# A change to a kernel

A Trainium2 kernel in raw Bass. Each change is traced through the code before it is run; then its result is given, and at the end why.

## The inputs

From the reference program:

~~~python
D_MODEL = 1024
BATCH = 1
SEQ = 512
DEPTH = 2
CHUNK = 64
HEAD_DIM = 64
ATT_HEADS = 6
ATT_WIDTH = ATT_HEADS * HEAD_DIM
ATT_LEFT_CHUNKS = 8
ATT_BAND = (ATT_LEFT_CHUNKS + 1) * CHUNK
REL_CLIP = 128
CONV_WIDTH = D_MODEL // 4
CONV_KERNEL = 31
RET_HEADS = 6
RET_WIDTH = RET_HEADS * HEAD_DIM
D_MIX = ATT_WIDTH + CONV_WIDTH + RET_WIDTH
D_IN = 3 * ATT_WIDTH + 2 * CONV_WIDTH + 4 * RET_WIDTH
SPLITS = (ATT_WIDTH, 2 * ATT_WIDTH, 3 * ATT_WIDTH,
          3 * ATT_WIDTH + 2 * CONV_WIDTH,
          3 * ATT_WIDTH + 2 * CONV_WIDTH + RET_WIDTH,
          3 * ATT_WIDTH + 2 * CONV_WIDTH + 2 * RET_WIDTH,
          3 * ATT_WIDTH + 2 * CONV_WIDTH + 3 * RET_WIDTH)
D_FF = 4 * D_MODEL
ROPE_BASE = 10000.0
EPS = 1e-6
NEG_INF = -1e30
DEPTH_2 = 1
ATTN_PATTERNS = ((128, 1), (512, 4), (2048, 16))
N_PATTERNS = 3
HEADS_PER_PATTERN = 4
N_ATTN_HEADS = N_PATTERNS * HEADS_PER_PATTERN
ATTN_WIDTH = N_ATTN_HEADS * HEAD_DIM
Q_BLOCK = 128
REL_BUCKETS = 32
def setup_inputs(seed=0):
    out = dict(first_inputs(seed))
    for name, value in second_inputs(seed + 1).items():
        if name != "x":
            out[name + "_2"] = value
    return out
def setup_inputs(seed=0):
    import zlib
    import numpy as np
    out = dict(_drawn_inputs(seed))
    spreads = {}
    factors = {'norm_mlp_pre': 3.026,
     'norm_mlp_post': 3.213,
     'conv_ln_g': 3.414,
     'conv_ln_b': 3.704,
     'ffn1_norm_2': 8.0,
     'mix_norm_2': 8.0,
     'ssm_a_re_2': 64.0,
     'ssm_a_im_2': 58.008,
     'ssm_log_dt_2': 64.0,
     'ssm_b_re_2': 64.0,
     'ssm_b_im_2': 64.0,
     'ssm_c_re_2': 64.0,
     'ssm_c_im_2': 64.0,
     'rel_table_2': 2.776,
     'mem_norm_2': 8.0,
     'ffn2_norm_2': 24.754,
     'final_norm_2': 8.006}
    for name, (base, spread) in spreads.items():
        noise = np.random.default_rng([zlib.crc32(name.encode()), seed]).standard_normal(out[name].shape)
        drawn = base * np.exp(spread * noise) if base else spread * noise
        out[name] = __import__('jax').numpy.asarray(drawn.astype(out[name].dtype))
    for name, factor in factors.items():
        out[name] = (out[name] * factor).astype(out[name].dtype)
    return out
~~~

## The kernel

This version passes the check below. Parts that the changes do not touch are left out, as marked.

~~~python
from contextlib import ExitStack
import concourse.bass as bass
import numpy as np
from concourse import mybir
F32 = mybir.dt.float32
F32R = mybir.dt.float32r
I32 = mybir.dt.int32
ALU = mybir.AluOpType
ACT = mybir.ActivationFunctionType
AX_X = mybir.AxisListType.X
P = 128
SEQ = 512
TOKT = SEQ // P
DM = 1024
KD = DM // P
DEPTH = 2
HD = 64
# ... lines 18 to 24 left out
CHUNK = 64
REL_CLIP = 128
D_FF = 4096
EPS = 1e-6
MASKED = -1e30
# ... lines 30 to 55 left out
    def __init__(self, rows, cols, w, kt, kind, src="", group=None, narrow=False):
        self.rows, self.cols, self.w, self.kt, self.kind, self.src = rows, cols, w, kt, kind, src
# ... lines 58 to 77 left out
        b.last = b.group is None or n + 1 == len(pieces) or pieces[n + 1].group != b.group
# ... lines 79 to 82 left out
        b.bank = 0 if b.narrow else 2 * (b.g % 2)
# ... lines 84 to 127 left out
    for half in range(2):
# ... lines 129 to 183 left out
def build(nc, ins, outs):
# ... lines 185 to 189 left out
    with ExitStack() as ctx:
        def at(name, shape, dt, kb):
            return nc.alloc_sbuf_tensor_at(name, shape, dt, offset=BASE + int(kb * 1024))
# ... lines 193 to 198 left out
        x_sb = at("x_sb", [P, KD, SEQ], F32, 48)
        h_hi = at("h_hi", [P, KD, SEQ], F32R, 64)
        h_lo = at("h_lo", [P, KD, SEQ], F32R, 80)
        FZ = 96
        OZ = FZ + 88
        out_sb = at("out_sb", [P, KD, SEQ], F32, OZ)
        CZ = OZ + 16
        fixed = at("fixed", [P, 4 * P], F32, CZ)
        ident, ones, head_ones, swap = [fixed[:, P * i:P * i + P] for i in range(4)]
        rs = at("rs", [P, SEQ], F32, CZ + 2)
# ... lines 209 to 246 left out
        bank = [ctx.enter_context(nc.psum_tensor(f"gemm{i}", [P, SEQ], F32)) for i in range(4)]
        s_ps = [ctx.enter_context(nc.psum_tensor(f"score{i}", [P, SEQ], F32)) for i in range(2)]
        t_ps = ctx.enter_context(nc.psum_tensor("turned", [P, SEQ], F32))
        o_ps = ctx.enter_context(nc.psum_tensor("mixed", [P, SEQ], F32))
# ... lines 251 to 262 left out
        S = {n: sem(n) for n in names}
# ... lines 264 to 266 left out
        def load_block(sp, b, t=ONCE):
# ... lines 268 to 301 left out
        def round_half(act, n, m):
# ... lines 303 to 306 left out
            act.activation(half_of(w_hi, b, m), half_of(w_raw, b, m),
                           ACT.Copy).then_inc(S["w_rounded"] if m else S["half_rounded"], 1)
        def rest_half(dve, n, m, halves):
# ... lines 310 to 312 left out
            else:
                dve.wait_ge(S["half_rounded"], halves)
            dve.tensor_tensor(half_of(w_lo, b, m), half_of(w_raw, b, m), half_of(w_hi, b, m).bitcast(F32),
                              ALU.subtract).then_inc(S["w_rest"] if m else S["half_rest"], 1)
        def product(pe, b, hi, lo, t=ONCE, ready=None, k0=None, width=SEQ, tokens=None, between=None, halfway=None, tile_ready=None, each=None):
# ... lines 318 to 321 left out
            for m in range(b.tiles):
                if b.first and b.need[m]:
                    pe.wait_ge(S["g_free"], t.t(b.need[m]))
                for k in range(b.kt):
# ... lines 326 to 339 left out
                    for j, (lhs, rhs) in enumerate(trio):
                        mm = pe.matmul(dst, lhs, rhs, start=b.first and k == 0 and j == 0,
# ... lines 342 to 344 left out
                    if each and k < b.kt - 1:
                        each(m, k)
                mm.then_inc(S["units"], 1)
                if each:
                    each(m, b.kt - 1)
# ... lines 350 to 353 left out
        def partial(pe, b, hi, lo, ks, ready=None):
# ... lines 355 to 357 left out
            for k in ks:
                if ready is not None:
                    pe.wait_ge(S["h_ready"], ready + k + 1)
                for m in range(b.tiles):
                    if k == 0 and b.need[m]:
                        pe.wait_ge(S["g_free"], b.need[m])
                    c = slice(m * P, (m + 1) * P)
                    dst = bank[b.bank + m][:]
                    pe.matmul(dst, wh[:, k, c], hi[:, k, :], start=k == 0, stop=False)
                    pe.matmul(dst, wh[:, k, c], lo[:, k, :], start=False, stop=False)
                    mm = pe.matmul(dst, wl[:, k, c], hi[:, k, :], start=False, stop=k == b.kt - 1)
                    if k == b.kt - 1:
                        mm.then_inc(S["units"], 1)
        def tile_of(b, m, width=SEQ):
            if b.kind == "feat":
                return bank[b.bank + m][:, 0:width]
            return bank[b.bank + m // 2][:, (m % 2) * 256:(m % 2) * 256 + b.w]
        def norm_squares(act, i, src, sq, wait=None, tiles=range(KD)):
            for k in tiles:
                if wait is not None:
                    act.wait_ge(wait[0], wait[1] + k + 1)
                act.activation(sq[:, k, :], src[:, k, :], ACT.Square).then_inc(S["squares"], 1)
        def norm_add(pe, i, sq, k, n=SEQ):
            pe.wait_ge(S["squares"], KD * (i - 1) + k + 1)
            mm = pe.matmul(o_ps[:, 0:n], ones[:], sq[:, k, :], start=k == 0, stop=k == KD - 1)
# ... lines 383 to 388 stand in the diff
            base = added_by(i) - (KD - 2)
            for k in range(1, stop):
                pool.wait_ge(S["squares"], KD * (i - 1) + k + 1)
                if k > 1:
                    pool.wait_ge(S["sq_added"], base + k - 1)
                pool.tensor_tensor(sq[:, 0, :], sq[:, 0, :], sq[:, k, :], ALU.add).then_inc(S["sq_added"], 1)
        def added_total(pe, i, sq):
            pe.wait_ge(S["sq_added"], added_by(i))
            pe.matmul(o_ps[:], ones[:], sq[:, 0, :], start=True, stop=False)
            norm_add(pe, i, sq, KD - 1)
        def norm_turn(pe, lay):
            pe.wait_ge(S["rs_ready"], 1 + 4 * lay)
            for q in range(TOKT):
                mm = pe.matmul(o_ps[:, q:q + 1], rs[0:1, P * q:P * q + P], ones[0:1, 0:1], start=True, stop=True)
            mm.then_inc(S["norm_turned"], 1)
        def log_and_exp(act):
            act.preload_act_table_set("natural_log_exp_and_others")
        def norm_rooted(act, i, n=SEQ):
            act.wait_ge(S["norm_sum"], i)
            act.activation(rs[:, 0:n], o_ps[:, 0:n], ACT.Ln, scale=1.0 / DM, bias=eps_c[:, 0:1]).then_inc(S["norm_log"], 1)
# ... lines 409 to 418 stand in the diff
        def norm_turned(dve, lay):
            dve.wait_ge(S["norm_turned"], lay + 1)
            dve.tensor_scalar(inverse, o_ps[:, 0:TOKT], 1.0, None, ALU.mult).then_inc(S["norm_inv"], 1)
        def norm_scale(dve, i, k, src, dst, gain, n=SEQ):
            if k == 0:
                dve.wait_ge(S["rs_ready"], i)
            dve.scalar_tensor_tensor(out=dst[:, k, :], in0=src[:, k, :], scalar=gain[:, k:k + 1], in1=rs[:, 0:n],
                                     op0=ALU.mult, op1=ALU.mult).then_inc(S["normed"], 1)
        def split_hi(act, j, src, wait_sem, wait_base, hi=h_hi, tiles=range(KD)):
            for k in tiles:
                act.wait_ge(wait_sem, wait_base + k + 1)
                act.activation(hi[:, k, :], src[:, k, :], ACT.Copy).then_inc(S["norm_hi"], 1)
        def pre_norm_dve(dve, i, j, gain, n=SEQ, src=x_sb, tmp=out_sb, hi=h_hi, lo=h_lo, tiles=range(KD + 1)):
# ... lines 432 to 438 left out
        def raw_hi(act, k, gain):
            act.activation(h_hi[:, k, :], x_sb[:, k, :], ACT.Copy, scale=gain[:, k:k + 1]).then_inc(S["norm_hi"], 1)
        def raw_rest(dve, j, k, gain):
            dve.wait_ge(S["norm_hi"], KD * j + k + 1)
            dve.scalar_tensor_tensor(out=h_lo[:, k, :], in0=x_sb[:, k, :], scalar=gain[:, k:k + 1],
                                     in1=h_hi[:, k, :].bitcast(F32), op0=ALU.mult,
                                     op1=ALU.subtract).then_inc(S["h_ready"], 1)
        def add_square(dve, i, k, sq):
            base = added_by(i) - (KD - 2)
            dve.wait_ge(S["squares"], KD * (i - 1) + k + 1)
            if k > 1:
                dve.wait_ge(S["sq_added"], base + k - 1)
            dve.tensor_tensor(sq[:, 0, :], sq[:, 0, :], sq[:, k, :], ALU.add).then_inc(S["sq_added"], 1)
        HALF = SEQ // 2
        def first_tile(dve, i, gain, normed, p):
            for c, root, value, scaled, added in (
                    (slice(0, HALF), S["rs_half"], p + 1, S["scaled_half"], S["x_half"]),
                    (slice(HALF, SEQ), S["rs_ready"], i, S["normed"], S["x_done"])):
# ... lines 457 to 460 left out
                dve.tensor_tensor(x_sb[:, 0, c], x_sb[:, 0, c], out_sb[:, 0, c], ALU.add).then_inc(added, 1)
            dve.wait_ge(S["x_half"], p + 1)
        def post_norm_dve(dve, i, gain, normed, j, next_gain, sq, p, copied=None):
            for k in range(KD):
# ... lines 465 to 472 left out
                dve.tensor_tensor(x_sb[:, k, :], x_sb[:, k, :], out_sb[:, k, :], ALU.add).then_inc(S["x_done"], 1)
# ... lines 474 to 476 left out
        def split_x(act, i, sq, gain, wait, tiles=range(KD)):
            for k in tiles:
                act.wait_ge(wait[0], wait[1] + k + 1)
                raw_hi(act, k, gain)
                act.activation(sq[:, k, :], x_sb[:, k, :], ACT.Square).then_inc(S["squares"], 1)
# ... lines 482 to 485 left out
        def opening(pe, pair, i, sq, ready, order=OPENING, turned=None):
            held = []
            for n, at in enumerate(order):
# ... lines 489 to 493 left out
                else:
# ... lines 495 to 512 left out
                    for b in held:
                        wh = view(w_hi, b)
                        for m in range(b.tiles):
                            mm = pe.matmul(bank[b.bank + m][:], wh[:, k, m * P:(m + 1) * P], h_lo[:, k, :],
# ... lines 517 to 547 left out
        W_OUT = 13
        UP = [17, 33]
# ... lines 550 to 650 left out
        def layer_tensor(pe, lay):
# ... lines 652 to 654 left out
            def layer_norm_mean(j):
                mat, tiles, _ = LN[j]
                for q, m in enumerate(tiles):
                    mm = pe.matmul(t_ps[:], mat[:], out_sb[:, m, :], start=q == 0, stop=q == len(tiles) - 1)
                mm.then_inc(S["ln_mean"], 1)
            def layer_norm_var(j):
                mat, tiles, _ = LN[j]
                pe.wait_ge(S["ln_sq_s"], cnt("ln_sq_s", sum(len(LN[q][1]) for q in range(j + 1))))
                for q, m in enumerate(tiles):
                    mm = pe.matmul(t_ps[:], mat[:], sq_tile(m), start=q == 0, stop=q == len(tiles) - 1)
# ... lines 665 to 677 left out
            def turn(s):
# ... lines 679 to 684 left out
                for j in range(q + 1):
                    mm = pe.transpose(t_ps[:, P * j:P * j + P], probs[:, s % 4, P * j:P * j + P], ident[:])
                mm.then_inc(S["turned_ps"], 1)
            def mix_two(s):
# ... lines 689 to 692 left out
                for j in range(q + 1):
                    for e in range(2):
                        mm = pe.matmul(o_ps[HD * e:HD * e + HD, P * q:P * q + P], value(HD * (h + e), j),
# ... lines 696 to 754 left out
            def pair_var(j):
                pe.wait_ge(S["ln_sq_s"], cnt("ln_sq_s", 2 + j))
                for q in range(TOKT):
                    mm = pe.matmul(t_ps[:, 2 * q:2 * q + 2], sq_tile(4 + j)[:, P * q:P * q + P],
                                   head_ones[:, 0:P:HD], start=True, stop=True)
                mm.then_inc(S["ln_var"], 1)
            def pair_spread(j):
                pe.wait_ge(S["ret_inv"], cnt("ret_inv", j))
                for q in range(TOKT):
                    for head in range(2):
                        one = pair_inverse[:, 2 * q + head:2 * q + head + 1].broadcast_to([P, HD])
                        mm = pe.matmul(t_ps[HD * head:HD * head + HD, P * q:P * q + P], one, ident[:],
# ... lines 767 to 794 left out
            first, second = plan1[W_OUT], plan1[W_OUT + 1]
# ... lines 796 to 814 left out
            for half in range(2):
                first = plan1[UP[half]]
# ... lines 817 to 863 left out
        def layer_scalar(act, lay):
# ... lines 865 to 885 left out
            def layer_norm_root(j):
                act.wait_ge(S["ln_var"], cnt("ln_var", j + 1))
                to, src = (pair_inverse, t_ps[:, 0:2 * TOKT]) if j else (conv_rs, t_ps[:])
# ... lines 889 to 897 left out
            def exponents(i):
                if i < N_ATT:
                    q = att_steps[i][1]
                    act.wait_ge(S["maxed"], cnt("maxed", i + 1))
                    act.activation(probs[:, i % 4, 0:P * (q + 1)], probs[:, i % 4, 0:P * (q + 1)], ACT.Exp,
                                   bias=tiny[:, i % 4:i % 4 + 1],
                                   accum_out=tiny[:, 4 + i % 4:5 + i % 4]).then_inc(S["exped"], 1)
            def softmax(i):
# ... lines 906 to 915 left out
                if i >= 3 and (i - 2) % (2 * TOKT) == 0:
                    pair = (i - 2) // (2 * TOKT)
# ... lines 918 to 955 left out
            for q in range(2):
                act.wait_ge(S["ln_done"], cnt("ln_done", q + 1))
                act.activation(out_sb[:, 3 + q, :], out_sb[:, 3 + q, :], ACT.Silu, scale=ln_g[:, q:q + 1],
                               bias=ln_b[:, q:q + 1]).then_inc(S["act_own"], 1)
# ... lines 960 to 990 left out
                    act.activation(sq_f[:, k, :], tile_of(b, m), ACT.Square).then_inc(S["squares"], 1)
# ... lines 992 to 1010 left out
            first, second = plan1[UP[0]:UP[0] + 2]
# ... lines 1012 to 1045 left out
        def layer_vector(dve, lay, step):
# ... lines 1047 to 1195 left out
            dve.wait_ge(S["rs_ready"], N0 + 2)
            def activated(b, i, t, half):
# ... lines 1198 to 1203 left out
                for m in range(2):
                    at_tile = i * 4 + (2 * j + m)
                    dve.wait_ge(S["f_hi_s"], cnt("f_hi_s", 16 * half + i * 4 + (2 * j + m + 1)))
                    dve.tensor_tensor(f_lo[:, at_tile, :], tt[:, 2 * j + m, :],
                                      f_hi[:, at_tile, :].bitcast(F32), ALU.subtract).then_inc(S["f_ready"], 1)
            first, second = plan1[UP[0]:UP[0] + 2]
# ... lines 1210 to 1225 left out
            for b in plan1[DOWN[1]:DOWN[1] + 8]:
                ending = b.i == DOWN[1] + 7
                if b.last:
                    for m in range(2):
                        k = (b.i - DOWN[1]) // 2 * 2 + m
                        dve.wait_ge(S["units"], b.u0 + m + 1)
                        dve.tensor_tensor(out_sb[:, k, :], out_sb[:, k, :], tile_of(b, m),
# ... lines 1233 to 1247 left out
        v2 = at("v2", [P, TOKT, A2], F32, FZ + 48)
# ... lines 1249 to 1266 left out
        z_sin = at("z_sin", [P, 2, 2, SEQ], F32, 56)
        sp_ = at("state_par", [P, 24, STILES], F32, CZ + 5.5)
        t5a = at("t5a", [P, SLOTS, MEM], F32, FZ + 60)
# ... lines 1270 to 1276 stand in the diff
        low = at("low", [P, SEQ], F32, FZ + 86)
        rden = at("rden", [P, SEQ], F32, FZ + 88)
        ya = at("ya", [P, 2, SEQ], F32, FZ + 90)
# ... lines 1280 to 1288 left out
        keep1 = [rs[:], spare_bc[:]]
        keep2 = [rs[:], spare_x[:, 0, :], spare_x[:, 1, :], spare_end[:]]
        glu_b_t = [rs[:], spare_end[:]]
# ... lines 1292 to 1310 left out
        gains2 = {n: par2[:, 8 * i:8 * i + 8] for i, n in enumerate(("ffn1", "mem", "mix", "ffn2", "final"))}
        a_re, a_im, log_dt = (par2[:, 40 + 16 * i:56 + 16 * i] for i in range(3))
        ssm_d = par2[:, 88:92]
        names2 = ["mem_in", "bc_in", "time_in", "mat_zero", "mats", "turns_a", "turns_s", "fract", "fract_low", "phased",
                  "trig_s", "rotated", "summed", "scanned", "z_sin_s", "z_cos_s", "real_s", "x_kept_s", "x_back", "coef_a",
                  "coef_t", "bbar_s", "turned_b", "bt_s", "values_turned", "values_kept", "bu_ps", "bu_read", "state_s", "y_ps", "y_read", "y_s", "gelu_s",
# ... lines 1317 to 1323 stand in the diff
        n_proj = AT2["gate2"] - first_q
        slot_at = {}
        for s in range(STILES):
            slot_at[divmod((s * 2 * n_proj + STILES // 2) // STILES, 2)] = s
        def slot_of(b, m):
            half, left = divmod(m + 1, b.tiles // 2)
            return slot_at.get((b.i - first_q, half - 1)) if left == 0 else None
        flat_values = rs
# ... lines 1332 to 1356 left out
            h, g, i = steps2[s]
            return (P * (i - 1), 2 * P) if g == 0 and i else (P * i, P)
        def bias_of(s):
            h, g, i = steps2[s]
# ... lines 1361 to 1366 stand in the diff
                    for b in plan2[start:start + body]:
                        load_block(sp, b, Turn(i, dn=body))
            load_loop(0, 11, 2)
            load_loop(AT2["ffn1_down"], 4, 4)
# ... lines 1371 to 1380 left out
            sp.dma_start(x_kept, x_sb[:]).then_inc(S["x_kept_s"], 16)
# ... lines 1382 to 1397 left out
                    sp.wait_ge(S["y_s"], 4)
                    sp.dma_start(t5a[:], A["t5_near"]).then_inc(S["t5_in"], 16)
                    sp.dma_start(t5b[:], A["t5_far"]).then_inc(S["t5_in"], 16)
            for b in plan2[AT2["gate0"] + 3:AT2["ffn2_up"]]:
# ... lines 1402 to 1409 stand in the diff
        MIX_TILES = [range(0, 3), range(3, 5), range(5, KD)]
        def third_tensor(pe):
            cnt = counts(DEPTH)
            N0 = 1 + 4 * DEPTH
            def ffn(name, g_base, i0, sq, ready, order=OPENING):
# ... lines 1415 to 1419 left out
                for i in range(2):
                    for b in plan2[down:down + 8]:
                        product(pe, b, g_hi, g_lo, Turn(i, dn=8, du=16, dt=4),
                                tile_ready=(S["g2_s"], g_base) if i == 0 and b.i < down + 4 else None)
# ... lines 1424 to 1428 left out
            for b in plan2[AT2["mk"]:AT2["u"]]:
                def norm_total(m):
                    if b.i == AT2["mk"] and m == 0:
                        added_total(pe, N0 + 2, x2_sq)
# ... lines 1433 to 1437 left out
            def turn_values(n):
# ... lines 1439 to 1443 left out
                for i in range(TOKT):
                    mm = pe.transpose(t_ps[:, P * i:P * i + P], flat_values[:, P * i:P * i + P], ident[:])
                mm.then_inc(S["values_turned"], 1)
                values[0] = n + 1
            def turn_b(s):
# ... lines 1449 to 1454 left out
                for j in range(2):
                    mm = pe.transpose(t_ps[:, P * j:P * j + P], b_mat[:, s % 4, j, :], ident[:])
                mm.then_inc(S["turned_b"], 1)
            def scan_in(s):
# ... lines 1459 to 1461 left out
                for j in range(2):
                    mm = pe.matmul(s_ps[j][:], b_turned[:, s % 2, P * j:P * j + P], u_sb[:, s // 4, :],
                                   start=True, stop=True)
                mm.then_inc(S["bu_ps"], 1)
            def scan_out(s):
# ... lines 1467 to 1470 left out
                for j in range(2):
                    mm = pe.matmul(o_ps[:], c_mat[:, s % 4, j, :], state[:, s % 2, j, :],
                                   start=s % 4 == 0 and j == 0, stop=s % 4 == 3 and j == 1)
                mm.then_inc(S["y_ps"], 1)
# ... lines 1475 to 1493 left out
            def score_free(n):
# ... lines 1495 to 1498 left out
                elif n >= 2:
                    pe.wait_ge(S["s2_exp"], n - 1)
# ... lines 1501 to 1505 left out
            def scores2(s):
                h, g, i = steps2[s]
                t, r = 2 * g + h // 2, slice(HD * (h % 2), HD * (h % 2) + HD)
# ... lines 1509 to 1513 left out
            def turn2(n):
# ... lines 1515 to 1517 left out
                else:
                    pe.wait_ge(S["s2_exp"], n + 1)
                if n:
                    pe.wait_ge(S["s2_turn"], n)
                else:
                    pe.wait_ge(S["bt_s"], STILES)
                for j in range(size // P):
                    mm = pe.transpose(t_ps[:, P * j:P * j + P], row2[:, n % 3, P * j:P * j + P], ident[:])
                mm.then_inc(S["s2_turn_ps"], 1)
            def mix_x(n):
                h, i = xsteps[n]
                pe.wait_ge(S["s2_turn"], n + 1)
# ... lines 1530 to 1536 left out
                for j in range(MEMT):
                    mm = pe.matmul(mix2_bank[h % 2][:, P * i:P * i + P], mv[:, j, P * h:P * h + P],
                                   row2_t[:, n % 2, P * j:P * j + P], start=j == 0, stop=j == MEMT - 1)
                mm.then_inc(S["s2_mix"], 1)
            def mix_two(s):
                h, g, i = steps2[s]
# ... lines 1543 to 1549 stand in the diff
                    else:
# ... lines 1551 to 1569 stand in the diff
                        if n < NX:
                            scores_x(n + e)
                        elif n < N_ALL:
                            scores2(n + e - NX)
# ... lines 1574 to 1594 left out
                else:
                    if j == 0:
                        pe.wait_ge(S["rest2"], 10)
                    product(pe, b, ya_hi, ya_lo)
# ... lines 1599 to 1605 stand in the diff
            def silu_by_root(base):
                with pool.Fori(0, 11) as i:
                    for m in range(2):
                        pool.wait_ge(S["silu"], base + i * 2 + (m + 1))
                        pool.tensor_tensor(swi[:, m, :], swi[:, m, :], rs[:], ALU.mult).then_inc(S["silu_r"], 1)
# ... lines 1611 to 1619 left out
            def mats(s):
# ... lines 1621 to 1624 left out
                for q in range(2):
                    r = slice(SSM_N * q, SSM_N * q + SSM_N)
                    c = slice(32 * b + 16 * q, 32 * b + 16 * q + 16)
                    f = slice(SSM_G * s, SSM_G * s + SSM_G)
# ... lines 1629 to 1631 left out
            def whole_turns(s):
                if s >= 2:
                    pool.wait_ge(S["fract"], s - 1)
                to = phase[:, s % 2, :]
                pool.tensor_scalar(to, time_t[:], sp_[:, 9, s:s + 1], MAGIC, ALU.mult,
                                   ALU.add).then_inc(S["turns_a"], 1)
                pool.wait_ge(S["turns_a"], s + 1)
                pool.tensor_scalar(to, to, MAGIC, None, ALU.subtract).then_inc(S["turns_s"], 1)
# ... lines 1640 to 1669 left out
            for a in range(HEAD_PAIRS):
                first, over, _ = sums_of(a, 0)
                if a:
                    pool.wait_ge(S["s2_mix"], N_ALL)
# ... lines 1674 to 1681 left out
                for g in range(PATTERNS):
                    to, den, m = sums_of(a, g)
                    pool.wait_ge(S["weigh"], PATTERNS * a + g + 1)
                    step(pool.tensor_tensor(den, den, m, ALU.mult))
                    step(pool.tensor_tensor(to, to, m, ALU.mult))
                    if g:
                        step(pool.tensor_tensor(over, over, den, ALU.add))
                        step(pool.tensor_tensor(first, first, to, ALU.add))
# ... lines 1690 to 1692 left out
            for q in range(4):
                pool.wait_ge(spill[q], spill_base[q] + 32)
            pool.dma_start(x_sb[:], x_kept).then_inc(S["x_back"], 16)
# ... lines 1696 to 1701 stand in the diff
            J0 = 3 * DEPTH
            def evacuate(b, dst, func=ACT.Copy, scale=1.0, width=SEQ, m0=0):
                for m in range(b.tiles):
                    act.wait_ge(S["units"], b.u0 + (m + 1 if b.kind == "feat" else m // 2 * 2 + 2))
                    act.activation(dst(m), tile_of(b, m, width), func, scale=scale).then_inc(S["g_free"], 1)
            def ffn(name, i0):
# ... lines 1708 to 1713 left out
                def round_gated(b, i, t):
                    for m in range(2):
                        act.wait_ge(S["g_free"], t.t(b.t0 + m + 1))
                        act.activation(g_hi[:, i * 2 + m, :], swi[:, 2 + m, :], ACT.Copy).then_inc(S["g2_hi"], 1)
                first, second = plan2[up:up + 2]
                open_act(act, i0, first)
                gate(first, 0, ONCE)
                round_gated(second, 0, ONCE)
                round_block(act, second.n + 2)
                with act.Fori(1, 11) as i:
                    t = Turn(i, dn=2, du=4, dt=4)
                    gate(first, i, t)
                    round_block(act, first.n + 2, t)
# ... lines 1727 to 1729 left out
                def down_pair(i):
                    for q in range(2):
                        for b in plan2[down + 4 * q:down + 4 * q + 4]:
# ... lines 1733 to 1735 left out
                            if name == "ffn2" and b.i == down + 4 * q + 1 and k >= 0:
                                norm_squares(act, N0 + 4, x_sb, out_sb, wait=(S["g_free"], summed), tiles=(k, k + 1))
                            if name == "ffn1" and b.i == down + 4 * q + 1 and k >= 0:
                                act.wait_ge(S["h_ready"], cnt("h_ready", 2 * KD))
                                norm_squares(act, N0 + 2, x_sb, x2_sq, wait=(S["g_free"], summed), tiles=(k, k + 1))
# ... lines 1741 to 1750 left out
            norm_squares(act, N0 + 2, x_sb, x2_sq, wait=(S["g_free"], plan2[AT2["ffn1_down"]].t0), tiles=(KD - 2, KD - 1))
# ... lines 1752 to 1768 left out
            act.activation(sp_[:, 7, :], sp_[:, 5, :], ACT.Sin, scale=-1.0,
                           bias=quarter[:, 0:1]).then_inc(S["coef_a"], 1)
# ... lines 1771 to 1782 left out
            def copy_b(s):
# ... lines 1784 to 1786 left out
                act.activation(b_turned[:, s % 2, :], t_ps[:, 0:2 * P], ACT.Copy).then_inc(S["bt_s"], 1)
# ... lines 1788 to 1790 left out
            for b in plan2[AT2["q"]:AT2["gate2"]]:
                for m in range(b.tiles):
# ... lines 1793 to 1796 left out
                    if n is not None:
                        c = 256 + P * n
                        act.wait_ge(S["values_turned"], n + 1)
                        act.activation(v2[:, :, c:c + P], t_ps[:].rearrange("p (i f) -> p i f", i=TOKT),
                                       ACT.Copy).then_inc(S["values_kept"], 1)
                    act.wait_ge(S["units"], b.u0 + (m + 1 if b.kind == "feat" else m // 2 * 2 + 2))
                    src = tile_of(b, m)
                    if b.i < AT2["v"]:
                        to, t = (q2, 2 * (b.i - AT2["q"]) + m) if b.i < AT2["k"] else (k2, 2 * (b.i - AT2["k"]) + m)
# ... lines 1806 to 1822 left out
                    act.activation(dst, src, ACT.Copy).then_inc(S["g_free"], 1)
# ... lines 1824 to 1832 left out
            def copy_turned(n):
                size = MEM if n < NX else keys_of(n - NX)[1]
                act.wait_ge(S["s2_turn_ps"], n + 1)
                if n >= 2:
                    act.wait_ge(S["s2_mix"], n - 1)
                act.activation(row2_t[:, n % 2, 0:size], t_ps[:, 0:size], ACT.Copy).then_inc(S["s2_turn"], 1)
            def copy_mixed(group):
                a, g = divmod(group, PATTERNS)
                act.wait_ge(S["s2_mix"], NX + GROUP * (group + 1))
# ... lines 1842 to 1844 left out
                for dst, src in zip(sums_of(a, g), (mix2_bank[0], mix2_bank[1], bank[3])):
# ... lines 1846 to 1848 left out
                    act.activation(d, s_, ACT.Copy).then_inc(S["s2_out"], 1)
# ... lines 1850 to 1854 left out
            def exponent2(n):
                act.wait_ge(S["s2_max"], n + 1)
                if n < NX:
                    act.activation(row2[:, n % 3, :], s_ps[n % 2][:, 0:MEM], ACT.Exp, scale=P ** -0.5,
                                   bias=peak[:, N2 + n:N2 + n + 1],
                                   accum_out=peak[:, 64 + n % 2:65 + n % 2]).then_inc(S["s2_exp"], 1)
                else:
# ... lines 1862 to 1868 stand in the diff
                if n == N_ALL:
                    act.wait_ge(S["s2_ps"], N_ALL)
                    for q in range(4):
                        act.wait_ge(spill[q], spill_base[q] + 32)
                    for j, t in enumerate((1, 3, 5)):
# ... lines 1874 to 1879 left out
                if left == 0 and 1 <= group <= XH:
                    h = group - 1
                    act.wait_ge(S["s2_mix"], TOKT * (h + 1))
                    act.activation(yx[:, h, :], mix2_bank[h % 2][:], ACT.Copy).then_inc(S["yx_s"], 1)
# ... lines 1884 to 1888 left out
                if YS_AT <= n < YS_AT + 4:
                    act.wait_ge(S["s2_mix"], NX)
                    act.activation(ys_hi[:, n - YS_AT, :], u_sb[:, n - YS_AT, :],
                                   ACT.Copy).then_inc(S["ys_hi_s"], 1)
            for b in plan2[AT2["gate2"]:AT2["branch"]]:
                for m in range(2):
# ... lines 1895 to 1910 left out
                    act.activation(dst, tile_of(b, m), ACT.Copy).then_inc(S["g_free"], 1)
# ... lines 1912 to 1923 left out
            def merged_hi(tiles):
                for t in tiles:
                    act.wait_ge(S["merged"], t + 1)
                    act.activation(mg_hi[t], total[t], ACT.Copy).then_inc(S["mg_hi_s"], 1)
            for (kind, j), b in branches:
                if (kind, j) == ("b", 0):
                    act.wait_ge(S["s2_mix"], N_ALL)
                    act.wait_ge(S["yx_s"], XH)
                    for k in range(4):
                        act.activation(yx_hi[:, k, :], yx[:, k, :], ACT.Copy).then_inc(S["y_hi_s"], 1)
                if kind == "b":
                    act.wait_ge(S["g_free"], b.t0)
                    for m in range(2):
# ... lines 1937 to 1939 left out
                        act.activation(glu_b_t[m], tile_of(b, m), ACT.Sigmoid if j else ACT.Copy).then_inc(S["g_free"], 1)
# ... lines 1941 to 1953 left out
                if (kind, j) == ("a", 1):
                    act.wait_ge(S["ya_s"], HEAD_PAIRS)
                    for k in range(2):
                        act.activation(ya_hi[:, k, :], ya[:, k, :], ACT.Copy).then_inc(S["y_hi_s"], 1)
# ... lines 1958 to 1967 left out
            merged_hi(range(6, KD))
            for b in plan2[AT2["w_out2"]:AT2["ffn2_up"]]:
                k = 2 * (b.i - AT2["w_out2"])
# ... lines 1971 to 1978 stand in the diff
            cnt = counts(DEPTH)
            def ffn(name, g_base, i0):
                up, down = AT2[name + "_up"], AT2[name + "_down"]
                def by_root(b, i, t):
                    dve.wait_ge(S["g_free"], t.t(b.t0))
                    for m in range(2):
                        dve.wait_ge(S["units"], t.u(b.u0 + m + 1))
                        dve.tensor_tensor(swi[:, m, :], tile_of(b, m), rs[:], ALU.mult).then_inc(S["g_free"], 1)
                def gated(b, i, t):
# ... lines 1988 to 1991 left out
                    for m in range(2):
                        dve.wait_ge(S["g2_hi"], g_base + i * 2 + (m + 1))
                        dve.tensor_tensor(g_lo[:, i * 2 + m, :], swi[:, 2 + m, :], g_hi[:, i * 2 + m, :].bitcast(F32),
                                          ALU.subtract).then_inc(S["g2_s"], 1)
                def mem_scaled():
                    pre_norm_dve(dve, N0 + 1, J0 + 1, gains2["mem"], MEM, mem_sb, mem_t, m_hi, m_lo)
                first, second = plan2[up:up + 2]
                rest_block(dve, first.n + 2)
                dve.wait_ge(S["rs_ready"], i0)
                by_root(first, 0, ONCE)
                gated(second, 0, ONCE)
                rest_block(dve, second.n + 2)
                with dve.Fori(1, 11) as i:
                    t = Turn(i, dn=2, du=4, dt=4)
                    by_root(first, i, t)
                    rest_block(dve, first.n + 2, t)
                    gated(second, i, t)
                    rest_block(dve, second.n + 2, t)
                def down_pair(i):
                    for q in range(2):
                        for b in plan2[down + 4 * q:down + 4 * q + 4]:
                            t = Turn(i, dn=8, du=16, dt=4)
                            if b.last:
# ... lines 2015 to 2083 left out
            def phase_step(s, part):
                if s == STILES:
                    return
                to = trig[:, s % 2, 1, :]
# ... lines 2088 to 2172 left out
            def combined(a):
                first, over, _ = sums_of(a, 0)
# ... lines 2175 to 2294 left out
            for b in plan2[AT2["w_out2"]:AT2["ffn2_up"]]:
                for m in range(2):
                    k = 2 * (b.i - AT2["w_out2"]) + m
                    dve.wait_ge(S["units"], b.u0 + m + 1)
                    dve.tensor_tensor(x_sb[:, k, :], x_sb[:, k, :], tile_of(b, m), ALU.add).then_inc(S["g_free"], 1)
# ... lines 2300 to 2309 stand in the diff
                begin_sync(sp)
                for lay in range(DEPTH):
                    layer_sync(sp, lay)
                third_sync(sp)
            @block.tensor
            def _(pe):
                begin_tensor(pe)
                for lay in range(DEPTH):
# ... lines 2318 to 2320 left out
            def _(pool):
                for lay in range(DEPTH):
# ... lines 2323 to 2325 left out
            def _(act):
                begin_scalar(act)
                for lay in range(DEPTH):
# ... lines 2329 to 2331 left out
            def _(dve):
# ... lines 2333 to 2338 left out
                for lay in range(DEPTH):
                    layer_vector(dve, lay, step)
                third_vector(dve, step)
def packed(plan, *mats):
    mats = dict(mats)
    out = np.zeros((len(plan), P, WSIZE), np.float32)
    for n, b in enumerate(plan):
        a = mats[b.src][b.rows:b.rows + b.kt * P, b.cols:b.cols + b.w]
# ... lines 2347 to 2363 left out
def constants():
    half = HD // 2
# ... lines 2366 to 2389 left out
def laid_out(a):
# ... lines 2391 to 2403 left out
    bias = a["attn_rel_bias"][:, :, np.clip(SEQ - P + p - c, -REL_CLIP, REL_CLIP) + REL_CLIP]
    bias = np.where((p < CHUNK) & (c >= SEQ - CHUNK), np.float32(MASKED), bias)
# ... lines 2406 to 2436 left out
~~~

## The check

Each version is built for the chip and then run in the instruction-level simulator with its race detector on. The run must end, and the outputs must be finite and agree with the reference within bounds. A version can fail by a data race, a semaphore race, a deadlock, NaN or inf, wrong values, a read of memory that it has not written, or a refusal by the build. The simulator fills memory that was never written with NaN and refuses most reads of bytes that still belong to an earlier tile. The race detector takes semaphore waits and drains, with what follows from them, as order. Queue order serves between TensorE's matmuls and transposes, except in the row-tile case below; on another engine it does not order a compute instruction's write after an earlier compute instruction's read, whatever the distance. It also counts as data races, when nothing orders them, two engines on one PSUM bank and 32-partition quadrant, reads included; two matmuls from different row tiles of one tiling mode into one bank and quadrant; and two Pool instructions in which different Q7 cores both read or both write the same 16 partitions, the cores being counted from each operand's start partition. A wait on an engine's compute instruction covers its earlier compute instructions. Most reads of SBUF or PSUM bytes last written under another tensor's name are refused, padding included.

## Change 1, to the kernel above

~~~diff
--- before.py
+++ after.py
@@ -383,6 +383,7 @@
             if k == KD - 1:
                 mm.then_inc(S["norm_sum"], 1)
         MEM_NORM = 2 + 4 * DEPTH
+        LAST_NORM = 5 + 4 * DEPTH
         def added_by(i):
             return (KD - 2) * (i if i < MEM_NORM else i - 1)
         def squares_added(pool, i, sq, stop=KD - 1):
@@ -409,10 +410,15 @@
             act.wait_ge(S["norm_log"], i)
             act.activation(rs[:, 0:n], rs[:, 0:n], ACT.Exp, scale=-0.5).then_inc(S["rs_ready"], 1)
         def root_in_halves(act, i, p):
-            act.wait_ge(S["norm_sum"], i)
+            if i == LAST_NORM:
+                act.wait_ge(S["sum_half"], 1)
+            else:
+                act.wait_ge(S["norm_sum"], i)
             act.activation(rs[:, 0:HALF], o_ps[:, 0:HALF], ACT.Ln, scale=1.0 / DM, bias=eps_c[:, 0:1]).then_inc(S["log_half"], 1)
             act.wait_ge(S["log_half"], p + 1)
             act.activation(rs[:, 0:HALF], rs[:, 0:HALF], ACT.Exp, scale=-0.5).then_inc(S["rs_half"], 1)
+            if i == LAST_NORM:
+                act.wait_ge(S["norm_sum"], i)
             act.activation(rs[:, HALF:SEQ], o_ps[:, HALF:SEQ], ACT.Ln, scale=1.0 / DM, bias=eps_c[:, 0:1]).then_inc(S["norm_log"], 1)
             act.wait_ge(S["norm_log"], i)
             act.activation(rs[:, HALF:SEQ], rs[:, HALF:SEQ], ACT.Exp, scale=-0.5).then_inc(S["rs_ready"], 1)
@@ -1270,7 +1276,7 @@
         t5b = at("t5b", [P, 2, SLOTS, P], F32, FZ + 64)
         row2 = at("row2", [P, 3, MEM], F32, FZ + 68)
         row2_t = at("row2_t", [P, 2, MEM], F32, FZ + 71)
-        peak = at("peak", [P, 80], F32, FZ + 73)
+        peak = at("peak", [P, 80 + 48], F32, FZ + 73)
         mix2_bank = [o_ps, bank[2]]
         pv = at("pv", [P, 2, PATTERNS, SEQ], F32, 48)
         mb = at("mb", [P, 2 * PATTERNS, SEQ], F32, FZ + 74)
@@ -1317,7 +1323,7 @@
                   "t5_in", "s2_ps", "s2_bias", "s2_max", "s2_exp", "s2_prob", "s2_turn_ps", "s2_turn", "s2_mix", "s2_out",
                   "low_s", "weigh", "lowest", "pool_own", "pv_sum", "ya_s", "yx_s", "ys_hi_s", "y_hi_s", "rest2", "merged", "mg_hi_s", "mg_s",
                   "spill0", "spill1", "spill2", "spill3", "gates_in", "gate_n_in", "sig", "glu_mul",
-                  "g2_hi", "g2_s", "final_s", "stored"]
+                  "g2_hi", "g2_s", "sum_half", "gained", "final_s", "final_p", "stored"]
         S.update({n: sem(n) for n in names2})
         n_up, n_down = F2T, F2T - 2
         first_q = AT2["q"]
@@ -1361,6 +1367,8 @@
             if g == 0:
                 return t5a[:, h, :] if i else t5a[:, h, P:2 * P]
             return t5b[:, g - 1, h, :]
+        FINAL_PAIRS = (0, 4, 2, 6)
+        POOL_PAIR = 4
         def third_sync(sp):
             def load_loop(start, turns, body):
                 with sp.Fori(0, turns) as i:
@@ -1402,8 +1410,11 @@
                 load_block(sp, b)
             load_loop(AT2["ffn2_up"], 11, 2)
             load_loop(AT2["ffn2_down"], 4, 4)
-            for k in range(0, KD, 2):
-                sp.wait_ge(S["final_s"], k + 2)
+            for n, k in enumerate(FINAL_PAIRS):
+                if k == POOL_PAIR:
+                    sp.wait_ge(S["final_p"], 2)
+                else:
+                    sp.wait_ge(S["final_s"], (6, 8)[n // 2] if n else 4)
                 sp.dma_start(outs[0].rearrange("(k p) t -> p k t", p=P)[:, k:k + 2],
                              out_sb[:, k:k + 2, :]).then_inc(S["stored"], 16)
             sp.wait_ge(S["stored"], KD // 2 * 16)
@@ -1543,7 +1554,6 @@
                 n = NX + s
                 k0, size = keys_of(s)
                 group = s // GROUP
-                pe.wait_ge(S["s2_turn"], n + 2)
                 if i == 0:
                     if group:
                         pe.wait_ge(S["s2_out"], 3 * group)
@@ -1551,19 +1561,21 @@
                         pe.wait_ge(S["yx_s"], XH)
                 c = slice(P * i, P * i + P)
                 halves = [slice(HD * e, HD * e + HD) for e in range(2)]
+                pe.wait_ge(S["s2_exp"], n + 2)
+                for to, first in ((bank[3], s), (mix2_bank[1], 80 + s)):
+                    for e in range(2):
+                        pe.matmul(to[halves[e], c], peak[:, first + e:first + e + 1].broadcast_to([P, HD]), ident[:],
+                                  start=True, stop=True)
+                pe.wait_ge(S["s2_turn"], n + 2)
                 for j in range(size // P):
                     last = j == size // P - 1
                     kt = k0 // P + j
                     for e in range(2):
                         f = 2 * P * g + HD * (h + e)
-                        pe.matmul(mix2_bank[0][halves[e], c], v2[:, kt, f:f + HD], row2_t[:, (n + e) % 2, P * j:P * j + P],
-                                  start=j == 0, stop=last)
-                    for e in range(2):
-                        pe.matmul(mix2_bank[1][halves[e], c], ones[:, 0:HD], row2_t[:, (n + e) % 2, P * j:P * j + P],
-                                  start=j == 0, stop=last)
-                for e in range(2):
-                    pe.matmul(bank[3][halves[e], c], peak[:, s + e:s + e + 1].broadcast_to([P, HD]), ident[:],
-                              start=True, stop=True).then_inc(S["s2_mix"], 1)
+                        mm = pe.matmul(mix2_bank[0][halves[e], c], v2[:, kt, f:f + HD],
+                                       row2_t[:, (n + e) % 2, P * j:P * j + P], start=j == 0, stop=last)
+                        if last:
+                            mm.then_inc(S["s2_mix"], 1)
             def attend2(n):
                 if n % 2 == 0:
                     for e in range(2):
@@ -1599,7 +1611,11 @@
             for b in plan2[AT2["w_out2"]:AT2["ffn2_up"]]:
                 product(pe, b, mg_hi, mg_lo, tile_ready=(S["mg_s"], 0) if b.i == AT2["w_out2"] else None)
             ffn("ffn2", F2T, N0 + 3, mix_sq, cnt("h_ready", 3 * KD), FIRST_OPENING)
-            added_total(pe, N0 + 4, out_sb)
+            pe.wait_ge(S["sq_added"], added_by(N0 + 4))
+            for half, signal in ((slice(0, HALF), "sum_half"), (slice(HALF, SEQ), "norm_sum")):
+                pe.matmul(o_ps[:, half], ones[:], out_sb[:, 0, half], start=True, stop=False)
+                pe.wait_ge(S["squares"], KD * (N0 + 4))
+                pe.matmul(o_ps[:, half], ones[:], out_sb[:, KD - 1, half], start=False, stop=True).then_inc(S[signal], 1)
         def third_gpsimd(pool):
             cnt = counts(DEPTH)
             N0 = 1 + 4 * DEPTH
@@ -1696,6 +1712,10 @@
             squares_added(pool, N0 + 3, mix_sq)
             silu_by_root(F2T)
             squares_added(pool, N0 + 4, out_sb)
+            pool.wait_ge(S["gained"], 2)
+            pool.wait_ge(S["rs_ready"], N0 + 4)
+            for k in (POOL_PAIR, POOL_PAIR + 1):
+                pool.tensor_tensor(out_sb[:, k, :], x_sb[:, k, :], rs[:], ALU.mult).then_inc(S["final_p"], 1)
         def third_scalar(act):
             cnt = counts(DEPTH)
             N0 = 1 + 4 * DEPTH
@@ -1862,7 +1882,8 @@
                     s = n - NX
                     size = keys_of(s)[1]
                     act.activation(row2[:, n % 3, 0:size], row2[:, n % 3, 0:size], ACT.Exp,
-                                   bias=peak[:, s:s + 1]).then_inc(S["s2_exp"], 1)
+                                   bias=peak[:, s:s + 1],
+                                   accum_out=peak[:, 80 + s:81 + s]).then_inc(S["s2_exp"], 1)
             def softmax2(n):
                 if 2 <= n <= N_ALL + 1:
                     copy_turned(n - 2)
@@ -1971,8 +1992,11 @@
                 split_x(act, N0 + 3, mix_sq, gains2["ffn2"], (S["g_free"], plan2[AT2["w_out2"]].t0), tiles=(k, k + 1))
                 round_block(act, b.n + 2)
             ffn("ffn2", N0 + 3)
+            act.wait_ge(S["squares"], KD * (N0 + 3) + KD - 2)
+            for k in (POOL_PAIR, POOL_PAIR + 1):
+                act.activation(x_sb[:, k, :], x_sb[:, k, :], ACT.Copy, scale=gains2["final"][:, k:k + 1]).then_inc(S["gained"], 1)
             norm_squares(act, N0 + 4, x_sb, out_sb, wait=(S["g_free"], plan2[AT2["ffn2_down"]].t0), tiles=(KD - 2, KD - 1))
-            norm_rooted(act, N0 + 4)
+            root_in_halves(act, N0 + 4, 2 * DEPTH)
         def third_vector(dve, step):
             N0 = 1 + 4 * DEPTH
             J0 = 3 * DEPTH
@@ -2300,10 +2324,18 @@
                     raw_rest(dve, J0 + 3, k, gains2["ffn2"])
                 rest_block(dve, b.n + 2)
             ffn("ffn2", F2T, N0 + 3)
+            def final(k, c):
+                dve.scalar_tensor_tensor(out=out_sb[:, k, c], in0=x_sb[:, k, c], scalar=gains2["final"][:, k:k + 1],
+                                         in1=rs[:, c], op0=ALU.mult, op1=ALU.mult).then_inc(S["final_s"], 1)
+            dve.wait_ge(S["rs_half"], 2 * DEPTH + 1)
+            for k in (0, 1):
+                final(k, slice(0, HALF))
             dve.wait_ge(S["rs_ready"], N0 + 4)
-            for k in range(KD):
-                dve.scalar_tensor_tensor(out=out_sb[:, k, :], in0=x_sb[:, k, :], scalar=gains2["final"][:, k:k + 1],
-                                         in1=rs[:], op0=ALU.mult, op1=ALU.mult).then_inc(S["final_s"], 1)
+            for k in (0, 1):
+                final(k, slice(HALF, SEQ))
+            for pair in FINAL_PAIRS[2:]:
+                for k in (pair, pair + 1):
+                    final(k, slice(0, SEQ))
         with nc.Block() as block:
             @block.sync
             def _(sp):
~~~

### Trace

1. The hunks, in order.
- `LAST_NORM = 5 + 4 * DEPTH` = 13 is added.
- `root_in_halves`: for i = 13 the first half waits on `sum_half`, and `norm_sum` is waited on only before the second half. Touches `o_ps`, `rs`.
- `peak` grows from 80 to 128 columns.
- New semaphores `sum_half`, `gained`, `final_p`.
- `FINAL_PAIRS`, `POOL_PAIR`; the stores go in order 0, 4, 2, 6.
- `mix_two`: two `peak` products per head go into `bank[3]` and `mix2_bank[1]` (`bank[2]`) before the `s2_turn` wait. The `ones` products go, and `s2_mix` moves to the last value product.
- `third_tensor`: the last norm's sum is made in two column halves of `o_ps`.
- `third_gpsimd`: Pool writes `out_sb` tiles 4 and 5.
- `exponent2`: `accum_out` goes to `peak[:, 80 + s]`.
- `third_scalar`: gains are applied in `x_sb` 4 and 5, then `root_in_halves`.
- `third_vector`: `final` on halves for tiles 0 and 1, then whole tiles 2, 3, 6, 7.

2. Space of `peak`. 128 columns of 4 bytes are 512 bytes, from FZ + 73 to FZ + 73.5 KiB. The next printed tensor, `mb`, starts at FZ + 74. If s runs to 47, the last accumulator column is 127 and fits. Columns 64 and 65 stay for the x steps. No overlap appears in the printed lines.

3. Is the row sum in `peak[:, 80 + s]` ready and right? ACT writes it with `s2_exp`. For the pair s, s+1 PE runs `pe.wait_ge(S["s2_exp"], n + 2)`, which covers both exponents. At s = 0 it reads columns 0, 1 and 80, 81; at s = 24, columns 104, 105. The product is `peak` broadcast, transposed, times `ident`: output row m, column t gets peak[t]. That is the per-token denominator on all 64 partitions. The old value was `ones` times the turned exponentials, which is the same sum. `turn2` waits for `s2_exp` directly in its else arm, so no later multiply on the self rows shows. The accumulator sums along the free dimension, as the Trainium skill's page on ScalarE activation tables states. Values agree.

4. Does taking the `peak` products before the `s2_turn` wait break a bank's reuse? For i == 0 the waits `s2_out >= 3 * group`, or `yx_s >= XH` in group 0, stand above the new matmuls, so evacuation of banks 2 and 3 is still covered. Other i write other columns in the same group before `copy_mixed`, which waits for `NX + GROUP * (group + 1)` mixes. The waits still stand in front.

5. `s2_mix` counts. Each pair still adds two, one per e at the last j. The last value product of e is also the last reader of `row2_t[:, (n + e) % 2]`. `copy_turned(n)` needs `n - 1`, so step n - 2 has finished its reads. The `peak` products come earlier on PE, and matmuls complete in program order. No count is lost. The `s2_exp` wait is implied by the later `s2_turn` wait, so it adds no cycle.

6. The final gains. ACT waits for `squares` at 8·12 + 6 = 102, so the squares of tiles 0 to 5 are done before `x_sb` 4 and 5 are overwritten. Those squares followed `g_free` for these tiles. Squares 6 and 7 read other tiles. Pool then waits for `gained >= 2` and `rs_ready >= 13`. The scaled values times `rs` give the same formula as the other tiles.

7. Pool writes `out_sb` 4 and 5, which its own adds read before. Does a wait order them? `rs_ready` 13 follows `norm_sum` 13, which follows PE's wait for `sq_added >= added_by(13)`, after the last add. Closed. Pool's operands are all in SBUF, hence legal.

8. The DVE early halves. `final(0, slice(0, HALF))` overwrites `out_sb[:, 0, 0:256]`. `rs_half >= 5` follows `sum_half`, which follows PE's first-half products, the only PE readers of those columns. The second-half product reads columns 256 to 511, written by DVE after `rs_ready`. Closed. With p = 4, `log_half` and `rs_half` reach 5, consistent with two earlier uses in each of two layers if p counts them from 0; those call sites are left out.

9. Stores. Pair 0 waits for `final_s` 4, which is two tiles times two halves. Pair 4 waits for `final_p` 2. For pair 2, n = 2 gives `(6, 8)[1]` = 8, and pair 6 also waits for 8. The DVE total is 4 + 4 = 8. So pair 2 waits longer than needed but is right, and no store hangs. `stored` reaches 64.

10. The split sum in `o_ps`. PE does, for columns 0:256, a start matmul, then a stop matmul with `sum_half`. It goes straight on to columns 256:512 with start=True. The second `pe.wait_ge(S["squares"], 104)` was already met in the first half. The clear of written bits is harmless to the finished first half, since data is kept and nothing accumulates there again.

11. Does anything keep ACT off the bank meanwhile? ACT passes `act.wait_ge(S["sum_half"], 1)` and issues Ln on `o_ps[:, 0:HALF]`. PE has no wait on `log_half` or any ACT signal between the halves. ACT waits for `norm_sum` only after that read and the Exp. Hence PE's two matmuls into `o_ps[:, HALF:SEQ]` and ACT's read of `o_ps[:, 0:HALF]` are unordered.

12. Are the two halves in different banks? `o_ps` is `[P, SEQ]` in F32: 512 × 4 = 2048 bytes, exactly one 2 KiB bank if placed as a bank. Both accesses cover all 128 partitions, so all four quadrants are shared. The Trainium skill's PSUM page says a TensorE write and a ScalarE read in one bank and quadrant collide even at disjoint columns. The check counts this as a data race. Before the change, ACT waited for `norm_sum`, after every write.

13. Weighing. The attention part, the stores, the gain and the Pool pair close on printed waits. The split root leaves a PE write and an ACT read on one bank with no order on any schedule; no earlier fault was found. The forecast is a data race, reported as a PSUM bank conflict on `o_ps` at the last norm.

Verdict before the run: it fails with a data race (chance of passing: 4 in 100).

### Result

The version failed with a data race.

~~~text
PsumBankConflict: PSUM bank conflict (core 0): Activation READ(mixed) and the earlier PE WRITE(mixed) both use PSUM bank 7, partitions 0-31, and nothing orders them: the earlier instruction is PE instruction #11082 and engine Activation is only synchronized with PE instructions through #11080.
Prior Instruction I-10529 :  PE Matmult wait:S[squares]>=104 out=[dt.float32@mixed_set+256:[[512, 128], [1, 256]]] in=[dt.float32@out_sb_55_set+3840:[[4096, 128], [1, 256]], dt.float32@fixed_56_set+128:[[512, 128], [1, 128]]] start_tensor_calc=False stop_tensor_calc=True tile_size=(128, 128) tile_position=(0, 0)  update:S[norm_sum]++1
Current Instruction I-13885 : ACT Activation wait:S[sum_half]>=1 out=[dt.float32@rs_57_set:[[512, 128], [1, 256]]] in=[dt.float32@mixed_set:[[512, 128], [1, 256]], dt.float32@eps_c_61_set:[[1, 128], [1, 1]], 0.0009765625, 0] func=ActivationFunctionType.Ln  update:S[log_half]++1
~~~

## Trying a fix

Steps 11 and 12 found this. PE #11082 is the second half's stop matmul (`mixed` +256, `norm_sum`); ACT's `Ln` on columns 0:256 is ordered only through #11080, which signals `sum_half`. The second half needs another bank: `t_ps`, whose attention use is over, keeps the split.

~~~diff
--- before.py
+++ after.py
@@ -420,5 +420,6 @@
             if i == LAST_NORM:
                 act.wait_ge(S["norm_sum"], i)
-            act.activation(rs[:, HALF:SEQ], o_ps[:, HALF:SEQ], ACT.Ln, scale=1.0 / DM, bias=eps_c[:, 0:1]).then_inc(S["norm_log"], 1)
+            second_sum = t_ps if i == LAST_NORM else o_ps
+            act.activation(rs[:, HALF:SEQ], second_sum[:, HALF:SEQ], ACT.Ln, scale=1.0 / DM, bias=eps_c[:, 0:1]).then_inc(S["norm_log"], 1)
             act.wait_ge(S["norm_log"], i)
             act.activation(rs[:, HALF:SEQ], rs[:, HALF:SEQ], ACT.Exp, scale=-0.5).then_inc(S["rs_ready"], 1)
@@ -1613,8 +1614,8 @@
             ffn("ffn2", F2T, N0 + 3, mix_sq, cnt("h_ready", 3 * KD), FIRST_OPENING)
             pe.wait_ge(S["sq_added"], added_by(N0 + 4))
-            for half, signal in ((slice(0, HALF), "sum_half"), (slice(HALF, SEQ), "norm_sum")):
-                pe.matmul(o_ps[:, half], ones[:], out_sb[:, 0, half], start=True, stop=False)
+            for to, half, signal in ((o_ps, slice(0, HALF), "sum_half"), (t_ps, slice(HALF, SEQ), "norm_sum")):
+                pe.matmul(to[:, half], ones[:], out_sb[:, 0, half], start=True, stop=False)
                 pe.wait_ge(S["squares"], KD * (N0 + 4))
-                pe.matmul(o_ps[:, half], ones[:], out_sb[:, KD - 1, half], start=False, stop=True).then_inc(S[signal], 1)
+                pe.matmul(to[:, half], ones[:], out_sb[:, KD - 1, half], start=False, stop=True).then_inc(S[signal], 1)
         def third_gpsimd(pool):
             cnt = counts(DEPTH)
~~~

ACT reads `o_ps` while PE writes only `t_ps`, and reads `t_ps` after `norm_sum`. Both groups open with `start=True`, and no count changes. Earlier evacuations of `t_ps` precede the squares and adds that PE waits for. The remaining risk is a use of `t_ps` in a left-out line near the end, or a second fault hidden by the first, such as an overlap with the wider `peak`. Both look unlikely. Chance of passing: 87 in 100.

The patched version passed the check.

The simulator run confirms that moving the second half of the sum to `t_ps` cures the race; the patched version was not run on a chip. It keeps the early first-half root and adds no order, at the price of a second bank for this sum. The forecast that earlier evacuations of `t_ps` come first rested partly on left-out lines; the run bears it out for the simulator. The printed lines show another place to mend, which was not run: PE could wait for `log_half` to reach 2 * DEPTH + 1 before it opens the second half in `o_ps`.

## Why change 1 failed

Two engines on one PSUM bank and 32-partition quadrant need an order even at disjoint columns. The rule is in the check's text and on the Trainium skill's PSUM page. Before the change, ACT's wait for `norm_sum` put its read behind every write of that sum.

On a chip. A chip would be exposed too: that page reports `PSUM_COLLISION` and wrong data for a TensorE write overlapping a ScalarE read in one bank and quadrant. Whether these two overlap in time on a chip was not run.

The trace in hindsight. Steps 11 and 12 decided it, and the run bears both out. Step 8's count of earlier `rs_half` uses rested on left-out call sites, and step 2's overlap check on printed tensors only; for the simulator, the passing run supports the first, and for the second only that no overlap does harm. The patched version keeps the `peak` sums, the Pool pair, the gains, the store order and the order through `sum_half`, so its run supports steps 3 to 9 there as well. Step 10's split also stands, with its second half in `t_ps`.

To carry over. When a PSUM sum is split by columns so that another engine can read the first half early, check whether both halves lie in one bank and quadrant; if so, put the halves in different banks, or make the reader wait for the last write to that bank, or the later writes wait for the read.
